# A change to a kernel

A Trainium2 kernel in Tile. Each change is traced through the code before it is run; then its result is given, and at the end why.

## The inputs

From the reference program:

~~~python
D_MODEL = 1024
BATCH = 1
SEQ = 512
DEPTH = 1
MOBA_HEADS = 8
MOBA_HEAD_DIM = 64
MOBA_BLOCK = 256
MOBA_TOPK = 3
MOBA_QCHUNK = 64
SWA_Q_HEADS = 8
SWA_KV_HEADS = 2
SWA_HEAD_DIM = 64
SWA_WINDOW = 128
SWA_BLOCK = 128
MEM_HEADS = 4
MEM_HEAD_DIM = 128
MEM_LEN = 256
NUM_BUCKETS = 32
MAX_EXACT = NUM_BUCKETS // 2
REL_MAX_DISTANCE = 128
N_SELF_HEADS = MOBA_HEADS + SWA_Q_HEADS
FFN_HIDDEN = 2816
CONV_WIDTH = 3
RMS_EPS = 1e-6
MOBA_W = MOBA_HEADS * MOBA_HEAD_DIM
SWA_QW = SWA_Q_HEADS * SWA_HEAD_DIM
SWA_KVW = SWA_KV_HEADS * SWA_HEAD_DIM
MEM_W = MEM_HEADS * MEM_HEAD_DIM
IN_SPLITS = (MOBA_W, MOBA_W, MOBA_W, SWA_QW, SWA_KVW, SWA_KVW, MEM_W, D_MODEL, D_MODEL, D_MODEL)
IN_WIDTH = 3 * MOBA_W + SWA_QW + 2 * SWA_KVW + MEM_W + 3 * D_MODEL
kernel_name = "hybrid_moba_swa_mem_convffn"
_drawn_inputs = setup_inputs
def setup_inputs(seed: int = 0) -> dict:
    key = jax.random.key(seed)
    ks = jax.random.split(key, 20)
    L, D, F = DEPTH, D_MODEL, FFN_HIDDEN
    return {
        "x": _normal(ks[0], (BATCH, SEQ, D), 1.0),
        "mem": _normal(ks[1], (BATCH, MEM_LEN, D), 1.0),
        "norm_mix_pre": 1.0 + _normal(ks[2], (L, D), 0.05),
        "norm_mix_post": 1.0 + _normal(ks[3], (L, D), 0.05),
        "norm_ffn_pre": 1.0 + _normal(ks[4], (L, D), 0.05),
        "norm_ffn_post": 1.0 + _normal(ks[5], (L, D), 0.05),
        "norm_mem": 1.0 + _normal(ks[6], (L, D), 0.05),
        "w_in": _normal(ks[7], (L, D, IN_WIDTH), D ** -0.5),
        "rel_bias": _normal(ks[8], (NUM_BUCKETS, N_SELF_HEADS), 0.3),
        "swa_sinks": _normal(ks[9], (L, SWA_Q_HEADS), 1.0),
        "w_mem_kv": _normal(ks[10], (L, D, 2 * MEM_W), D ** -0.5),
        "w_branch_moba": _normal(ks[11], (L, MOBA_W, D), MOBA_W ** -0.5),
        "w_branch_swa": _normal(ks[12], (L, SWA_QW, D), SWA_QW ** -0.5),
        "w_branch_mem": _normal(ks[13], (L, MEM_W, D), MEM_W ** -0.5),
        "w_out": _normal(ks[14], (L, D, D), D ** -0.5),
        "w_ffn_up": _normal(ks[15], (L, D, 2 * F), D ** -0.5),
        "ffn_conv_w": _normal(ks[16], (L, CONV_WIDTH, 2 * F), CONV_WIDTH ** -0.5),
        "ffn_conv_b": _normal(ks[17], (L, 2 * F), 0.02),
        "w_ffn_down": _normal(ks[18], (L, F, D), F ** -0.5),
    }
def setup_inputs(seed=0):
    import zlib
    import numpy as np
    out = dict(_drawn_inputs(seed))
    spreads = {}
    factors = {'ffn_conv_b': 3.461}
    for name, (base, spread) in spreads.items():
        noise = np.random.default_rng([zlib.crc32(name.encode()), seed]).standard_normal(out[name].shape)
        drawn = base * np.exp(spread * noise) if base else spread * noise
        out[name] = __import__('jax').numpy.asarray(drawn.astype(out[name].dtype))
    for name, factor in factors.items():
        out[name] = (out[name] * factor).astype(out[name].dtype)
    return out
~~~

## The kernel

This version passes the check below.

~~~python
import math
from contextlib import ExitStack
import numpy as np
import concourse.bass as bass
import concourse.tile as tile
from concourse import mybir
from concourse.masks import make_identity
from concourse._compat import with_exitstack
F32 = mybir.dt.float32
F32R = mybir.dt.float32r
AF = mybir.ActivationFunctionType
ALU = mybir.AluOpType
AX = mybir.AxisListType
PSUM = bass.MemoryType.PSUM
DRAM = bass.MemoryType.DRAM
P = 128
SEQ = 512
D = 1024
KD = D // P
TT = SEQ // P
MEM_LEN = 256
FH = 2816
NF = FH // P
EPS = 1e-6
BIG = 1e30
VLEN = 640
EARLY = 4
NG = 5
NS = 4 * NG
C_QMB, C_KMB, C_VMB, C_QSW, C_KSW, C_QME = 0, 512, 1024, 1536, 2048, 2304
C_GMB, C_GSW, C_GME = 2816, 3840, 4864
@with_exitstack
def tile_hybrid_layer(
    ctx: ExitStack,
    tc: tile.TileContext,
    x, mem, norm_mix_pre, norm_mix_post, norm_ffn_pre, norm_ffn_post, norm_mem,
    w_in, rel_bias, swa_sinks, w_mem_kv, w_branch_moba, w_branch_swa, w_branch_mem,
    w_out, w_ffn_up, ffn_conv_w, ffn_conv_b, w_ffn_down,
    onehot, maskrow, out,
):
    nc = tc.nc
    act, dve, pool, pe, sp = nc.scalar, nc.vector, nc.gpsimd, nc.tensor, nc.sync
    x2, mem2, out2 = x[0], mem[0], out[0]
    win, wkv = w_in[0], w_mem_kv[0]
    cp = ctx.enter_context(tc.tile_pool(name="cp", bufs=1))
    wp = ctx.enter_context(tc.tile_pool(name="wp", bufs=3))
    mp = ctx.enter_context(tc.tile_pool(name="mp", bufs=2))
    pp = ctx.enter_context(tc.tile_pool(name="pp", bufs=2, space=PSUM))
    dr = ctx.enter_context(tc.tile_pool(name="dr", bufs=1, space=DRAM))
    ctx.enter_context(tc.manual_schedule(engines={mybir.EngineType.PE}))
    ap_stack = ExitStack()
    ap = ap_stack.enter_context(tc.tile_pool(name="ap", bufs=2))
    count = [0]
    def T(pool_, shape, dt, tag, bufs=None):
        count[0] += 1
        kw = {} if bufs is None else {"bufs": bufs}
        return pool_.tile(shape, dt, tag=tag, name=f"{tag}_{count[0]}", **kw)
    def PT(tag):
        return T(pp, [P, 512], F32, tag, {"pj": 2, "s": 3, "t": 2, "o": 1}[tag])
    def ring():
        return T(ap, [P, 512], F32R, "r", 23)
    def oring():
        return T(ap, [P, 512], F32R, "oT", 16)
    def tiny(n):
        return T(cp, [P, n], F32, f"tiny{n}", 12)
    def split(hi, lo, src, scale=None, eng=dve):
        if scale is None:
            act.activation(hi, src, AF.Copy)
            eng.tensor_tensor(lo, src, hi.bitcast(F32), op=ALU.subtract)
        else:
            act.activation(hi, src, AF.Copy, scale=scale)
            dve.scalar_tensor_tensor(lo, src, scale, hi.bitcast(F32), op0=ALU.mult, op1=ALU.subtract)
    stream = []
    units = {}
    issued = [0]
    on_pool = set()
    def issue(upto):
        while issued[0] <= min(upto, len(stream) - 1):
            i = issued[0]
            src, into = stream[i]
            k, c = src.shape[0] // P, src.shape[1]
            raw = T(wp, [P, 1024], F32, "raw", 4)
            view = raw[:].rearrange("p (k c) -> p k c", k=k)
            sp.dma_start(view, src.rearrange("(k p) c -> p k c", p=P))
            if into is None:
                dst = [(T(wp, [P, 1024], F32R, "whi", 3)[:], T(wp, [P, 1024], F32R, "wlo", 3)[:])]
            else:
                dst = into()
            hi, lo = [], []
            n = max(1, k // len(dst))
            for j, (a, b) in enumerate(dst):
                a3, b3 = (w.rearrange("p (k c) -> p k c", k=n) for w in (a, b))
                part = view[:, j * n : (j + 1) * n, :] if k > 1 else view[:, :, j * c // len(dst) : (j + 1) * c // len(dst)]
                split(a3, b3, part, eng=pool if i in on_pool else dve)
                hi += [a3[:, q, :] for q in range(n)]
                lo += [b3[:, q, :] for q in range(n)]
            units[i] = (hi, lo)
            issued[0] += 1
    def block(src, into=None):
        stream.append((src, into))
        return len(stream) - 1
    def unit(i, ahead=2):
        issue(i + ahead)
        return units[i]
    def mm3(ps, wh, wl, xh, xl, start, stop):
        pe.matmul(ps, wh, xh, start=start, stop=False)
        pe.matmul(ps, wh, xl, start=False, stop=False)
        pe.matmul(ps, wl, xh, start=False, stop=stop)
    def product(idx, c0, act_h, act_l, kc, evac, n=SEQ, every=2, ahead=2):
        u = unit(idx, ahead)
        ps = PT("pj")
        for k in range(kc):
            mm3(ps[:, 0:n], u[0][k][:, c0 : c0 + P], u[1][k][:, c0 : c0 + P], act_h(k), act_l(k), k == 0, k == kc - 1)
            if (k + 1) % every == 0:
                if k == kc - 1:
                    evac(ps)
                yield
    class Filler:
        def __init__(self):
            self.tasks = []
            self.at = 0
            self.gen = None
        def add(self, name, *args, **kw):
            self.tasks.append((name, lambda: product(*args, **kw)))
        def add_gen(self, name, make):
            self.tasks.append((name, make))
        def step(self, n):
            for _ in range(n):
                for p_ in pending:
                    p_[0] += 1
                while self.at < len(self.tasks):
                    if self.gen is None:
                        self.gen = self.tasks[self.at][1]()
                    try:
                        next(self.gen)
                        break
                    except StopIteration:
                        self.gen = None
                        self.at += 1
        def until(self, name):
            last = max(i for i, t in enumerate(self.tasks) if t[0] == name)
            while self.at <= last:
                self.step(1)
    fill = Filler()
    pending = []
    def later(f):
        pending.append([0, f])
    def flush(age=2):
        while pending and pending[0][0] >= age:
            pending.pop(0)[1]()
    col = lambda c: block(win[:, c : c + P])
    def merge_blocks(gcol, wb, c2):
        return [col(gcol + (2 * c2 + j) * P) for j in range(2)] + [block(wb[:, c2 * 256 : c2 * 256 + 256])]
    def moba_blocks(pr):
        return [col(c + pr * P) for c in (C_KMB, C_QMB, C_VMB)]
    b_mem = [block(wkv[:, c * P : (c + 1) * P]) for c in range(4)]
    b_mem += [block(wkv[k * 256 : (k + 1) * 256, 512:1024]) for k in range(4)]
    b_qme = [col(C_QME + h * P) for h in range(4)]
    b_ksw, b_vsw = col(C_KSW), col(C_KSW + P)
    b_qsw = [col(C_QSW + pr * P) for pr in range(4)]
    b_gme = [merge_blocks(C_GME, w_branch_mem[0], c2) for c2 in range(4)]
    b_mb = [moba_blocks(0)]
    b_gsw = []
    for pr in range(1, 4):
        b_mb.append(moba_blocks(pr))
        b_gsw.append(merge_blocks(C_GSW, w_branch_swa[0], pr - 1))
    b_gsw.append(merge_blocks(C_GSW, w_branch_swa[0], 3))
    b_gmb = [merge_blocks(C_GMB, w_branch_moba[0], c2) for c2 in range(4)]
    b_up = [None] * (2 * NF)
    def up_block(i, into=None):
        c = i // 2 + NF * (i % 2)
        b_up[i] = block(w_ffn_up[0][:, c * P : (c + 1) * P], into)
    b_out = []
    out_home = {3: ring, 4: oring, 5: oring, 6: oring, 7: oring}
    for k in range(KD):
        home = out_home.get(k)
        b_out.append(block(w_out[0][k * P : (k + 1) * P, :], home and (lambda home=home: [(home()[:], home()[:]) for _ in range(2)])))
    up_block(0, lambda: [tuple(T(mp, [P, 1280], F32R, "P", 2)[:, 0:1024] for _ in range(2))])
    up_block(1, lambda: [tuple(T(ap, [P, 512], F32R, "pt", 5)[:] for _ in range(2)) for _ in range(2)])
    for i in range(2, 2 * NF):
        up_block(i)
    on_pool.update(b_mem[:3] + b_up[:3])
    issue(0)
    mem_t = []
    for t in range(2):
        mem_t.append([T(mp, [P, 512], F32, "mx", 8)[:] for _ in range(2)])
        for h in range(2):
            sp.dma_start(mem_t[t][h], mem2[t * P : (t + 1) * P, h * 512 : (h + 1) * 512])
    gains = T(mp, [P, 512], F32, "gt", 2)
    for j, g in enumerate((norm_mem, norm_mix_pre, norm_ffn_pre)):
        act.dma_start(gains[8 * j : 8 * j + 8, 0:P], g[0].rearrange("(k p) -> k p", p=P))
    ident = T(cp, [P, P], F32, "ident")
    make_identity(nc, ident)
    mhalf = T(cp, [P, 4], F32, "mhalf")
    pool.memset(mhalf[:], -0.5)
    def root(ss, r=None):
        v, r = tiny(1), tiny(1) if r is None else r
        dve.scalar_tensor_tensor(v[:], ss[:, 0:1], EPS, ss[:, 1:2], op0=ALU.add, op1=ALU.add)
        pool.tensor_tensor(r[:], v[:], mhalf[:, 0:1], op=ALU.pow)
        return r
    def rstd(halves, r=None):
        ss = tiny(2)
        junk = [T(mp, [P, 512], F32, "o", 3) for _ in range(2)]
        act.activation(junk[0][:], halves[0], AF.Square, scale=1.0 / math.sqrt(D), accum_out=ss[:, 0:1])
        dve.scalar_tensor_tensor(junk[1][:], halves[1], 1.0 / D, halves[1], op0=ALU.mult, op1=ALU.mult, accum_out=ss[:, 1:2])
        return root(ss, r)
    def norm_rows(halves):
        r = rstd(halves)
        dve.tensor_scalar(halves[0], halves[0], r[:], None, op0=ALU.mult)
        act.activation(halves[1], halves[1], AF.Copy, scale=r[:])
    def transposed(rows, k, tag, hi, lo, gcol):
        ps = PT(tag)
        n = len(rows) * P
        for t, halves in enumerate(rows):
            pe.transpose(ps[:, t * P : (t + 1) * P], halves[k // 4][:, (k % 4) * P : (k % 4 + 1) * P], ident[:])
        split(hi, lo, ps[:, 0:n], gam[:, gcol + k : gcol + k + 1])
    psg = PT("t")
    pe.transpose(psg[:, 0:24], gains[0:24, 0:P], ident[0:24, 0:24])
    gam = T(cp, [P, 24], F32, "gam")
    dve.tensor_copy(gam[:], psg[:, 0:24])
    crow = ffn_conv_w.rearrange("l t (c p) -> (l t c) p", p=P)
    brow = ffn_conv_b.rearrange("l (c p) -> (l c) p", p=P)
    memT = [oring() for _ in range(KD)]
    mem_h = lambda k: memT[k][:, 0:MEM_LEN]
    mem_l = lambda k: memT[k][:, MEM_LEN:SEQ]
    k_me, v_me = {}, []
    mem_sc = [T(cp, [P, 1], F32, f"mem_sc{t}") for t in range(2)]
    mem_r = T(mp, [P, 512], F32, "gt", 2)
    ones = mem_r[:, MEM_LEN : MEM_LEN + P]
    pool.memset(ones, 1.0)
    def mem_rows():
        ps = PT("o")
        for t in range(2):
            diag = T(mp, [P, 512], F32, "op", 2)
            dve.tensor_scalar(diag[:, 0:P], ident[:], rstd(mem_t[t], mem_sc[t])[:], None, op0=ALU.mult)
            pe.matmul(ps[:, t * P : (t + 1) * P], ones, diag[:, 0:P], start=True, stop=True)
        dve.tensor_copy(mem_r[:, 0:MEM_LEN], ps[:, 0:MEM_LEN])
    def scaled(ps):
        vs = T(mp, [P, 512], F32, "o", 3)
        dve.tensor_tensor(vs[:, 0:MEM_LEN], ps[:, 0:MEM_LEN], mem_r[:, 0:MEM_LEN], op=ALU.mult)
        return vs
    def keep_k_me(h):
        def f(ps):
            vs = scaled(ps)
            kt = ring()
            split(kt[:, 0:MEM_LEN], kt[:, MEM_LEN:SEQ], vs[:, 0:MEM_LEN])
            k_me[h] = kt
        return f
    def values_mem():
        banks = [PT("t") for _ in range(2)]
        for k in range(KD):
            u = unit(b_mem[4 + k // 2], 2)
            for t in range(2):
                xh, xl = mem_h(k)[:, t * P : (t + 1) * P], mem_l(k)[:, t * P : (t + 1) * P]
                pe.matmul(banks[t][:], xh, u[0][k % 2], start=k == 0, stop=False)
                pe.matmul(banks[t][:], xh, u[1][k % 2], start=False, stop=False)
                pe.matmul(banks[t][:], xl, u[0][k % 2], start=False, stop=k == KD - 1)
            if k == KD - 1:
                for t in range(2):
                    vh, vl = ring(), ring()
                    split(vh[:], vl[:], banks[t][:], mem_sc[t][:])
                    v_me.append((vh, vl))
            yield
    mem_turn = lambda k: transposed(mem_t, k, "ststs"[k % 5], mem_h(k), mem_l(k), 0)
    for h in range(4):
        fill.add(f"kme{h}", b_mem[h], 0, mem_h, mem_l, KD, keep_k_me(h), n=MEM_LEN, every=2 if h else 1, ahead=2 if h else 0)
    for k in range(5):
        mem_turn(k)
    for k in range(5, KD):
        fill.step(1)
        mem_turn(k)
    mem_rows()
    fill.until("kme0")
    issue(3)
    x_t = []
    for t in range(TT):
        if t < 2:
            x_t.append([T(mp, [P, 512], F32, "mx", 8)[:] for _ in range(2)])
        else:
            xt = T(mp, [P, 1280], F32, "P", 2)
            x_t.append([xt[:, 0:512], xt[:, 512:1024]])
        for h in range(2):
            sp.dma_start(x_t[t][h], x2[t * P : (t + 1) * P, h * 512 : (h + 1) * 512])
    fill.add_gen("vme", values_mem)
    for t in range(TT):
        fill.until(f"kme{max(0, t - 1)}")
        norm_rows(x_t[t])
    fill.until("kme3")
    hTh = T(mp, [P, KD, SEQ], F32R, "hT", 2)
    hTl = T(mp, [P, KD, SEQ], F32R, "hT", 2)
    ra, rb_ = T(mp, [P, 512], F32, "op", 2), T(mp, [P, 512], F32, "gt", 2)
    sp.dma_start(ra[:, 0:P], crow[0:P, :])
    sp.dma_start(rb_[0:4, 0:P], crow[P:132, :])
    sp.dma_start(rb_[4:48, 0:P], brow)
    for h in range(4):
        fill.step(1)
        transposed(x_t, 2 * h, "s", hTh[:, 2 * h, :], hTl[:, 2 * h, :], 8)
        fill.step(1)
        transposed(x_t, 2 * h + 1, "s", hTh[:, 2 * h + 1, :], hTl[:, 2 * h + 1, :], 8)
    psc = PT("o")
    pe.transpose(psc[:, 0:P], ra[:, 0:P], ident[:])
    pe.transpose(psc[:, P:176], rb_[0:48, 0:P], ident[0:48, 0:48])
    convw = T(cp, [P, 176], F32, "convw")
    dve.tensor_copy(convw[:], psc[:, 0:176])
    h_h = lambda k: hTh[:, k, :]
    h_l = lambda k: hTl[:, k, :]
    oh = T(mp, [P, 1280], F32, "P", 2)
    sp.dma_start(oh[:, 0:VLEN], onehot)
    rb = T(mp, [P, 512], F32, "o", 3)
    pool.memset(rb[:, 0:P], 0.0)
    sp.dma_start(rb[0:32, 0:16], rel_bias)
    mrow = T(mp, [P, 1280], F32, "P", 2)
    sp.dma_start(mrow[0:16, 0:VLEN], maskrow)
    sink = T(cp, [P, 8], F32, "sink")
    nsink = T(cp, [P, 8], F32, "nsink")
    sp.dma_start(sink[:], bass.AP(tensor=swa_sinks.tensor, offset=swa_sinks.offset, ap=[[0, P], [1, 8]]))
    bvec = dr.tile([16, VLEN], F32, name="bvec")
    def bias_rows():
        for c0, c1 in ((0, 512), (512, VLEN)):
            ps = PT("t")
            pe.matmul(ps[:, 0 : c1 - c0], rb[:, 0:P], oh[:, c0:c1], start=True, stop=True)
            dve.scalar_tensor_tensor(mrow[0:16, c0:c1], ps[0:16, 0 : c1 - c0], -1.0, mrow[0:16, c0:c1], op0=ALU.mult, op1=ALU.add)
        sp.dma_start(bvec[:], mrow[0:16, 0:VLEN])
    bias_tiles = {}
    def bias_tile(head):
        n = 512 if head < 8 else 256
        tb = T(ap, [P, 512], F32, "tb", 2)
        sp.dma_start(tb[:, 0:n], bass.AP(tensor=bvec.tensor, offset=bvec.offset + head * VLEN, ap=[[1, P], [1, n]]))
        bias_tiles[head] = tb
    got = {}
    def q_pair(name):
        def f(ps):
            qa, qb = ring(), ring()
            for q, s, o in ((qa, 0, 64), (qb, 64, 0)):
                act.activation(q[s : s + 64], ps[s : s + 64], AF.Copy, scale=-0.125)
                dve.scalar_tensor_tensor(q[o : o + 64], ps[s : s + 64], -0.125, q[s : s + 64].bitcast(F32), op0=ALU.mult, op1=ALU.subtract)
            got[name] = (qa, qb)
        return f
    def k_pair(name):
        def f(ps):
            res = []
            pr_ = ps[:, ::-1]
            for s, o in ((0, 64), (64, 0)):
                kh, kl = ring(), ring()
                act.activation(kh[s : s + 64], pr_[s : s + 64], AF.Copy)
                dve.tensor_tensor(kl[s : s + 64], pr_[s : s + 64], kh[s : s + 64].bitcast(F32), op=ALU.subtract)
                act.activation(kh[o : o + 64], kh[s : s + 64].bitcast(F32), AF.Copy)
                dve.tensor_copy(kl[o : o + 64], kl[s : s + 64].bitcast(F32))
                res.append((kh, kl))
            got[name] = res
        return f
    def v_pair(name):
        def f(ps):
            vs = T(mp, [P, 512], F32, "o", 3)
            act.activation(vs[:], ps[:, ::-1], AF.Copy)
            def turn():
                pt = PT("s")
                for b in range(TT):
                    pe.transpose(pt[:, b * P : (b + 1) * P], vs[:, b * P : (b + 1) * P], ident[:])
                p3 = pt[:].rearrange("p (b c) -> p b c", b=TT)
                res = []
                for j in range(2):
                    v3 = ring()[:].rearrange("p (b c) -> p b c", b=TT)
                    split(v3[:, :, 0:64], v3[:, :, 64:128], p3[:, :, j * 64 : (j + 1) * 64])
                    res.append(v3)
                got[name] = res
            later(turn)
        return f
    def normalize(pt_, offs, sums):
        rc = tiny(4)
        dve.reciprocal(rc[:], sums[:])
        for i, (o, n) in enumerate(offs):
            dve.tensor_scalar(pt_[:, o : o + n], pt_[:, o : o + n], rc[:, i : i + 1], None, op0=ALU.mult)
    def transpose_out(blocks):
        n = len(blocks) * P
        ps = PT("t")
        for i, b in enumerate(blocks):
            pe.transpose(ps[:, i * P : (i + 1) * P], b, ident[:])
        hi = T(ap, [P, 512], F32R, "pt", 5)
        lo = T(ap, [P, 512], F32R, "pt", 5)
        split(hi[:, 0:n], lo[:, 0:n], ps[:, 0:n])
        return hi, lo
    def pv(po, v3, b, o0, pair, m0, n, first=False, last=False):
        pe.matmul(po[:, o0 : o0 + n], v3[:, 3 - b, :], pair[0][:, m0 : m0 + n], start=first, stop=False, skip_group_check=True)
        pe.matmul(po[:, o0 : o0 + n], v3[:, 3 - b, :], pair[1][:, m0 : m0 + n], start=False, stop=last, skip_group_check=True)
    def o_half(po, opair, s):
        tmp = T(mp, [P, 512], F32, "o", 3)
        act.activation(tmp[0:64], po[64:128], AF.Copy)
        dve.tensor_tensor(opair[s : s + 64], po[0:64], tmp[0:64], op=ALU.add)
    def o_split(src):
        oh_, ol_ = oring(), oring()
        split(oh_[:], ol_[:], src)
        return oh_, ol_
    def self_scores(q, kk, i, k0, n, tb, dst, limit, mn, sm):
        ps = PT("s")
        for j in range(2):
            pe.matmul(ps[:, 0:n], q[:, i * P : (i + 1) * P], kk[j][:, k0 : k0 + n], start=j == 0, stop=j == 1)
        dve.tensor_tensor_reduce(dst, ps[:, 0:n], tb[:, 0:n], 1.0, limit, ALU.add, ALU.min, mn[:, i : i + 1])
        act.activation(dst, dst, AF.Exp, bias=mn[:, i : i + 1], scale=-1.0, accum_out=sm[:, i : i + 1])
    def moba_head(head, q, kk, v3, opair, s0):
        offs = [(0, 128), (128, 256), (384, 384), (768, 512)]
        p_ = T(mp, [P, 1280], F32, "P", 2)
        mn, sm = tiny(4), tiny(4)
        blk = lambda i, b: p_[:, offs[i][0] + (i - b) * P : offs[i][0] + (i - b + 1) * P]
        def score(i):
            o, n = offs[i]
            self_scores(q, kk, i, 512 - n, n, bias_tiles[head], p_[:, o : o + n], 3e38, mn, sm)
        for i in (3, 2, 1):
            score(i)
        yield
        score(0)
        normalize(p_, offs, sm)
        yield
        t0 = transpose_out([blk(i, 0) for i in range(4)])
        t1 = transpose_out([blk(1, 1), blk(2, 1), blk(3, 1), blk(3, 3)])
        yield
        po = PT("o")
        pv(po, v3, 0, 0, t0, 0, 512, first=True)
        t2 = transpose_out([blk(2, 2), blk(3, 2)])
        pv(po, v3, 1, 128, t1, 0, 384)
        pv(po, v3, 3, 384, t1, 384, 128)
        yield
        pv(po, v3, 2, 256, t2, 0, 256, last=True)
        o_half(po, opair, s0)
        yield
    def swa_head(head, q, kk, v3, opair, s0):
        offs = [(0, 128), (128, 256), (384, 256), (640, 256)]
        p_ = T(mp, [P, 1280], F32, "P", 2)
        mn, sm, es = tiny(4), tiny(4), tiny(4)
        blk = lambda i, b: p_[:, offs[i][0] + (i - b) * P : offs[i][0] + (i - b + 1) * P]
        def score(i):
            o, n = offs[i]
            self_scores(q, kk, i, (3 - i) * P, n, bias_tiles[8 + head], p_[:, o : o + n], nsink[:, head : head + 1], mn, sm)
        for i in (3, 2, 1):
            score(i)
        yield
        score(0)
        act.activation(es[:], mn[:], AF.Exp, bias=sink[:, head : head + 1])
        dve.tensor_tensor(sm[:], sm[:], es[:], op=ALU.add)
        normalize(p_, offs, sm)
        yield
        t0 = transpose_out([blk(0, 0), blk(1, 0), blk(2, 2), blk(3, 2)])
        t1 = transpose_out([blk(1, 1), blk(2, 1), blk(3, 3)])
        yield
        po = PT("o")
        pv(po, v3, 0, 0, t0, 0, 256, first=True)
        pv(po, v3, 2, 256, t0, 256, 256)
        pv(po, v3, 1, 128, t1, 0, 256)
        pv(po, v3, 3, 384, t1, 256, 128, last=True)
        o_half(po, opair, s0)
        yield
    def mem_head(h, q, kt, out_):
        qh, ql = q
        p_ = T(mp, [P, 1280], F32, "P", 2)
        mn, sm = tiny(4), tiny(4)
        for g in range(2):
            ps = PT("s")
            for j in range(2):
                isl = slice((2 * g + j) * P, (2 * g + j + 1) * P)
                dst = ps[:, j * 256 : (j + 1) * 256]
                pe.matmul(dst, qh[:, isl], kt[:, 0:256], start=True, stop=False)
                pe.matmul(dst, qh[:, isl], kt[:, 256:512], start=False, stop=False)
                pe.matmul(dst, ql[:, isl], kt[:, 0:256], start=False, stop=True)
            dve.tensor_reduce(mn[:, 2 * g : 2 * g + 2], ps[:].rearrange("p (a b) -> p a b", a=2), axis=AX.X, op=ALU.min)
            for j in range(2):
                i = 2 * g + j
                act.activation(p_[:, i * 256 : (i + 1) * 256], ps[:, j * 256 : (j + 1) * 256], AF.Exp, bias=mn[:, i : i + 1], scale=-1.0, accum_out=sm[:, i : i + 1])
            yield
        normalize(p_, [(i * 256, 256) for i in range(4)], sm)
        pts = [transpose_out([p_[:, i * 256 + b * P : i * 256 + (b + 1) * P] for i in range(4)]) for b in range(2)]
        yield
        po = PT("o")
        for b in range(2):
            mm3(po[:], v_me[b][0][:, h * P : (h + 1) * P], v_me[b][1][:, h * P : (h + 1) * P], pts[b][0][:], pts[b][1][:], b == 0, b == 1)
        out_.append(o_split(po[:]))
        yield
    def drive(gen, steps):
        for n in steps:
            next(gen)
            fill.step(n)
            flush()
        assert next(gen, None) is None
    merged, mT, gates = [], [], {}
    def add_merge(branch, c2, blocks, oT):
        def gate(j):
            def f(ps):
                g = T(mp, [P, 512], F32, "gt", 2)
                act.activation(g[:], ps[:], AF.Tanh, scale=0.5)
                gates[j] = g
            return f
        def mix(j):
            def f(ps):
                g, c = gates[j], 2 * c2 + j
                if branch == 0:
                    m = T(mp, [P, 512], F32, "mx", 8)
                    merged.append(m)
                    dve.scalar_tensor_tensor(m[:], g[:], 1.0, ps[:], op0=ALU.add, op1=ALU.mult)
                else:
                    dve.scalar_tensor_tensor(g[:], g[:], 1.0, ps[:], op0=ALU.add, op1=ALU.mult)
                    pool.tensor_tensor(merged[c][:], merged[c][:], g[:], op=ALU.add)
                if branch == 2:
                    mh, ml = ring(), ring()
                    split(mh[:], ml[:], merged[c][:], 0.5)
                    mT.append((mh, ml))
            return f
        for j in range(2):
            fill.add(f"gate{branch}_{2 * c2 + j}", blocks[j], 0, h_h, h_l, KD, gate(j))
        for j in range(2):
            fill.add(f"mix{branch}_{2 * c2 + j}", blocks[2], j * P, lambda k: oT[k][0][:], lambda k: oT[k][1][:], 4, mix(j))
    o_me, o_sw, o_mb = [], [], []
    def q_mem(h):
        def f(ps):
            qh, ql = ring(), ring()
            split(qh[:], ql[:], ps[:], -1.0 / math.sqrt(128.0))
            got[f"qme{h}"] = (qh, ql)
        return f
    add = lambda name, idx, evac: fill.add(name, idx, 0, h_h, h_l, KD, evac)
    for h in range(4):
        add(f"qme{h}", b_qme[h], q_mem(h))
    add("ksw", b_ksw, k_pair("ksw"))
    add("vsw", b_vsw, v_pair("vsw"))
    for pr in range(4):
        add(f"qsw{pr}", b_qsw[pr], q_pair(f"qsw{pr}"))
    fill.until("qme0")
    flush(0)
    fill.until("qme1")
    bias_rows()
    for h in range(4):
        fill.until(f"qme{h}")
        drive(mem_head(h, got[f"qme{h}"], k_me[h], o_me), (2, 3, 2, 1))
    bias_tile(8)
    dve.tensor_scalar(nsink[:], sink[:], -1.0, None, op0=ALU.mult)
    for c2 in range(4):
        add_merge(0, c2, b_gme[c2], o_me)
    def add_moba(pr):
        for nm, idx, kind in zip("kqv", b_mb[pr], (k_pair, q_pair, v_pair)):
            add(f"{nm}mb{pr}", idx, kind(f"{nm}mb{pr}"))
    add_moba(0)
    for pr in range(4):
        fill.until(f"qsw{pr}")
        flush(0)
        opair = T(mp, [P, 512], F32, "op", 2)
        for j in range(2):
            h = 2 * pr + j
            bias_tile(8 + h + 1 if h < 7 else 0)
            drive(swa_head(h, got[f"qsw{pr}"][j], got["ksw"][h // 4], got["vsw"][h // 4], opair, 64 * j), (2, 3, 2, 0))
        o_sw.append(o_split(opair[:]))
    for pr in range(1, 4):
        add_moba(pr)
        add_merge(1, pr - 1, b_gsw[pr - 1], o_sw)
    add_merge(1, 3, b_gsw[3], o_sw)
    for c2 in range(4):
        add_merge(2, c2, b_gmb[c2], o_mb)
    for pr in range(4):
        fill.until(f"vmb{pr}")
        if len(pending):
            fill.step(2)
            flush(0)
            fill.step(1)
        opair = T(mp, [P, 512], F32, "op", 2)
        for j in range(2):
            h = 2 * pr + j
            if h < 7:
                bias_tile(h + 1)
            drive(moba_head(h, got[f"qmb{pr}"][j], got[f"kmb{pr}"][j], got[f"vmb{pr}"][j], opair, 64 * j), (2, 3, 2, 1, 0))
        o_mb.append(o_split(opair[:]))
    fill.until("mix2_7")
    gpost = [T(ap, [P, 512], F32, "tb", 2) for _ in range(2)]
    for h in range(2):
        sp.dma_start(gpost[h][:], bass.AP(tensor=norm_mix_post.tensor, offset=norm_mix_post.offset + h * 512, ap=[[0, P], [1, 512]]))
    x1 = {}
    h1l = T(mp, [P, KD, SEQ], F32R, "hT", 2)
    h1h = T(mp, [P, KD, SEQ], F32R, "hT", 2)
    def residual(t):
        x1[t] = [T(mp, [P, 512], F32, "mx", 8) for _ in range(2)]
        for h in range(2):
            sp.dma_start(x1[t][h][:], x2[t * P : (t + 1) * P, h * 512 : (h + 1) * 512])
    def post_norm(banks, gain):
        ss = tiny(2)
        ys = []
        for h in range(2):
            junk = T(mp, [P, 512], F32, "o", 3)
            act.activation(junk[:], banks[h], AF.Square, scale=1.0 / math.sqrt(D), accum_out=ss[:, h : h + 1])
            if h:
                r = root(ss)
            y = T(mp, [P, 512], F32, "gt" if h else "op", 2)
            dve.tensor_tensor(y[:], banks[h], gain[h][:], op=ALU.mult)
            ys.append(y)
        return r, ys
    def mix_norm(t, banks):
        r, ys = post_norm([b[:] for b in banks], gpost)
        for h in range(2):
            dve.scalar_tensor_tensor(x1[t][h][:], ys[h][:], r[:], x1[t][h][:], op0=ALU.mult, op1=ALU.add)
        r2 = rstd([a[:] for a in x1[t]])
        for h in range(2):
            dve.tensor_scalar(ys[h][:], x1[t][h][:], r2[:], None, op0=ALU.mult)
        return [y[:] for y in ys]
    def h1_turn(half, rows, k, tag):
        c = slice(half * 256, half * 256 + 256)
        transposed(rows, k, tag, h1h[:, k, c], h1l[:, k, c], 16)
    def out_block(banks, k, t):
        hs, ls = units[b_out[k]]
        a = slice(t * P, (t + 1) * P)
        mh, ml = mT[k]
        for h in range(2):
            wh, wl = (w[h] if len(w) == 2 else w[0][:, h * 512 : (h + 1) * 512] for w in (hs, ls))
            st, end = k == 0, k == KD - 1
            pe.matmul(banks[h][:], mh[:, a], wh, start=st, stop=False)
            pe.matmul(banks[h][:], mh[:, a], wl, start=False, stop=False)
            pe.matmul(banks[h][:], ml[:, a], wh, start=False, stop=end)
    rows = [[], []]
    banks = [[PT(tg) for tg in tags] for tags in ("ss", "tt")]
    for k in range(KD):
        issue(b_out[k] + 2)
        out_block(banks[0], k, 0)
        if k < KD - 2:
            out_block(banks[1], k, 1)
        if 2 <= k < 2 + TT:
            residual(k - 2)
    rows[0].append(mix_norm(0, banks[0]))
    for k in range(KD - 2, KD):
        out_block(banks[1], k, 1)
    rows[0].append(mix_norm(1, banks[1]))
    last = [[PT("pj"), PT("pj")], [PT(tg) for tg in "so"]]
    for t in range(2, TT):
        for k in range(KD):
            out_block(last[t - 2], k, t)
            if t == TT - 1:
                h1_turn(0, rows[0], k, "t")
        rows[1].append(mix_norm(t, last[t - 2]))
    turn1 = lambda k: h1_turn(1, rows[1], k, "totstoto"[k])
    early = {}
    for i in range(EARLY):
        ps = PT("s" if i < 2 else "pj")
        u = units[b_up[i]] if i < 2 else unit(b_up[i], 1)
        for k in range(KD):
            mm3(ps[:, 0:256], u[0][k], u[1][k], h1h[:, k, 0:256], h1l[:, k, 0:256], k == 0, k == KD - 1)
            if i == EARLY - 1 and k >= KD - 3:
                turn1(k - (KD - 3))
        early[i] = (ps, u)
    turn1(3)
    ap_stack.close()
    fp = ctx.enter_context(tc.tile_pool(name="fp", bufs=2))
    c_tile = lambda: T(fp, [P, 512], F32, "c", 4)
    c_next = [c_tile()]
    gpair = [T(fp, [P, 4, 2, 256], F32, "G", NG) for _ in range(NG)]
    gsum = [T(fp, [P, 3, 512], F32, "S", NG - 1)[:] for _ in range(NG - 1)]
    grest = T(fp, [P, NF - NS, SEQ], F32, "gN", 1)
    def quarters(d):
        return [[gpair[d][:, 2 * c + r].rearrange("p j c -> p (j c)") for r in range(2)] for c in range(2)]
    def sums(d):
        (a11, a12), (a21, a22) = quarters(d)
        s1, s2, s4 = (gsum[d][:, i, :] for i in range(3))
        pool.tensor_tensor(s1, a21, a22, op=ALU.subtract)
        pool.tensor_tensor(s2, s1, a11, op=ALU.subtract)
        pool.tensor_tensor(a21, a11, a21, op=ALU.subtract)
        pool.tensor_tensor(s4, a12, s2, op=ALU.add)
    def up_products(i):
        if i in early:
            ps, u = early[i]
            a = 256
        else:
            u = unit(b_up[i])
            ps = PT("t" if i < EARLY + 2 else "pj")
            a = 0
        for k in range(KD):
            mm3(ps[:, a:512], u[0][k], u[1][k], h1h[:, k, a:512], h1l[:, k, a:512], k == 0, k == KD - 1)
            yield ps
    def conv(i, ps):
        ch = i // 2 + NF * (i % 2)
        c = c_next.pop() if c_next else c_tile()
        act.activation(c[:], ps[:], AF.Identity, scale=convw[:, 88 + ch : 89 + ch], bias=convw[:, 132 + ch : 133 + ch])
        dve.scalar_tensor_tensor(c[:, 1:512], ps[:, 0:511], convw[:, 44 + ch : 45 + ch], c[:, 1:512], op0=ALU.mult, op1=ALU.add)
        dve.scalar_tensor_tensor(c[:, 2:512], ps[:, 0:510], convw[:, ch : ch + 1], c[:, 2:512], op0=ALU.mult, op1=ALU.add)
        return c
    for f in range(NF):
        if f == 0:
            for k, banks in enumerate(zip(up_products(0), up_products(1))):
                if k + 4 < KD:
                    turn1(k + 4)
            issue(b_up[EARLY + 1])
        else:
            banks = [list(up_products(2 * f))[-1]]
        cg = conv(2 * f, banks[0])
        act.activation(cg[:], cg[:], AF.Gelu_apprx_tanh)
        if f:
            banks.append(list(up_products(2 * f + 1))[-1])
            issue(b_up[min(2 * f + 3, 2 * NF - 1)])
        cv = conv(2 * f + 1, banks[1])
        if f < NS:
            halves2 = lambda ap: ap.rearrange("p (c n) -> p c n", c=2)
            pool.tensor_tensor(gpair[f // 4][:, f % 2 :: 2, f % 4 // 2, :], halves2(cg[:]), halves2(cv[:]), op=ALU.mult)
        else:
            pool.tensor_tensor(grest[:, f - NS, :], cg[:], cv[:], op=ALU.mult)
        if f < NS - 4 and f % 4 == 3:
            sums(f // 4)
    gffn = [T(fp, [P, 512], F32, "gffn", 2) for _ in range(2)]
    for h in range(2):
        sp.dma_start(gffn[h][:], bass.AP(tensor=norm_ffn_post.tensor, offset=norm_ffn_post.offset + h * 512, ap=[[0, P], [1, 512]]))
    wd = w_ffn_down[0]
    bank = {t: [PT(tg) for tg in tags] for t, tags in ((0, "st"), (1, "st"), (2, ("s", "pj")), (3, ("o", "pj")))}
    big = [T(mp, [P, KD * SEQ], F32, "hT", 2) for _ in range(2)]
    part = [b[:, q * 1024 : (q + 1) * 1024] for b in big for q in range(4)]
    raw2, last_chain = part[0:5], part[5]
    gsum.append(big[1][:, 2048 : 2048 + 1536].rearrange("p (a c) -> p a c", c=512))
    sums(NG - 1)
    keep = [T(mp, [P, 1280], F32, "P", 2) for _ in range(2)]
    s_ = [t[:, 0:512] for t in keep]
    z5 = [t[:, 512:1024] for t in keep]
    u2 = [c_tile()[:] for _ in range(2)]
    chain = {}
    def quarter(d, r, c):
        return wd[d * 512 : (d + 1) * 512, c * 512 : (c + 1) * 512].rearrange("(j r p) c -> r p j c", j=2, r=2)[r]
    two = lambda ap: ap.rearrange("p (j c) -> p j c", j=2)
    def add_in(tile_, d, r, c):
        pool.dma_start(two(tile_), quarter(d, r, c), accum_op=ALU.add)
    seq = [(n, d) for n in (1, 5, 6, 3, 7, 4) for d in range(NG)]
    seq += [(0, k) for k in range(NS, NF)] + [(2, d) for d in range(NG)]
    def fetch_down(i):
        n, d = seq[i]
        if n == 1:
            chain[d] = T(wp, [P, 1024], F32, "raw", 4)[:] if d < 4 else last_chain
            sp.dma_start(two(chain[d]), quarter(d, 0, 0))
        elif n == 3:
            act.dma_start(two(raw2[d]), quarter(d, 1, 1))
        elif n == 2:
            sp.dma_start(two(chain[d]), quarter(d, 1, 0))
        elif n == 0:
            sp.dma_start(raw2[d - NS], wd[d * P : (d + 1) * P, :])
    ready = {}
    fetched = [0]
    def prepare(i):
        while fetched[0] <= min(i + 3, len(seq) - 1):
            fetch_down(fetched[0])
            fetched[0] += 1
        n, d = seq[i]
        if n == 0:
            q = d - NS
            w = raw2[q]
            both = [T(fp, [P, 1536], F32R, "S", NG - 1) for _ in range(2)]
            wh, wl = (b[:, 0:1024] for b in both)
            xh, xl = (b[:, 1024:1536] for b in both)
            x = grest[:, q, :]
        else:
            w = raw2[d] if n in (3, 7) else chain[d]
            wh, wl = T(wp, [P, 1024], F32R, "whi", 3)[:], T(wp, [P, 1024], F32R, "wlo", 3)[:]
            xh, xl = T(fp, [P, 512], F32R, "xh", 3)[:], T(fp, [P, 512], F32R, "xl", 3)[:]
            (a11, a12), (a21, a22) = quarters(d)
            s1, s2, s4 = (gsum[d][:, q, :] for q in range(3))
            x = {1: a11, 2: a12, 3: s4, 4: a22, 5: s1, 6: s2, 7: a21}[n]
        split(wh, wl, w)
        split(xh, xl, x)
        if n in (1, 5):
            add_in(chain[d], d, *{1: (0, 1), 5: (1, 1)}[n])
        elif n == 3:
            add_in(raw2[d], d, 0, 1)
        elif n == 7:
            add_in(chain[d], d, 1, 0)
        ready[i] = (wh, wl, xh, xl)
    prepared = [0]
    def upto(i):
        while prepared[0] <= min(i, len(seq) - 1):
            prepare(prepared[0])
            prepared[0] += 1
    def down3(ps, xh, xl, wh, wl, st, end):
        pe.matmul(ps[:], xh, wh, start=st, stop=False, skip_group_check=True)
        pe.matmul(ps[:], xh, wl, start=False, stop=False, skip_group_check=True)
        pe.matmul(ps[:], xl, wh, start=False, stop=end, skip_group_check=True)
    def rest(t, h, end=True):
        c, a = slice(h * 512, (h + 1) * 512), slice(t * P, (t + 1) * P)
        for i in range(NG * 6, NG * 6 + NF - NS):
            wh, wl, xh, xl = ready[i]
            k = seq[i][1]
            down3(bank[t][h], xh[:, a], xl[:, a], wh[:, c], wl[:, c], k == NS and t > 1 and h == 1, end and k == NF - 1)
    sq = {t: tiny(2) for t in range(TT)}
    scaled_y = {}
    def finish(t, h, src):
        junk = T(mp, [P, 512], F32, "o", 3)
        act.activation(junk[:], src, AF.Square, scale=1.0 / math.sqrt(D), accum_out=sq[t][:, h : h + 1])
        y = T(mp, [P, 512], F32, "gt" if h else "op", 2)
        dve.tensor_tensor(y[:], src, gffn[h][:], op=ALU.mult)
        scaled_y[t, h] = y
    def put(t):
        r = root(sq[t])
        for h in range(2):
            y = scaled_y[t, h]
            dve.scalar_tensor_tensor(y[:], y[:], r[:], x1[t][h][:], op0=ALU.mult, op1=ALU.add)
            (sp if h else act).dma_start(out2[t * P : (t + 1) * P, h * 512 : (h + 1) * 512], y[:])
    into = {1: (0, 0), 2: (0, 0), 5: (0, 1), 3: (0, 1), 6: (2, 0), 7: (2, 0), 4: (2, 0)}
    for i, (n, d) in enumerate(seq):
        upto(i + 2)
        if n == 0:
            if d == NF - 1:
                for t in (2, 3):
                    for h in range(2):
                        rest(t, h)
                        part_ = z5[t - 2] if h else s_[t - 2]
                        dve.tensor_tensor(part_, part_, bank[t][h][:], op=ALU.add)
                        finish(t, h, part_)
                    put(t)
                for t in (0, 1):
                    rest(t, 1)
                    dve.tensor_tensor(u2[t], bank[t][1][:], u2[t], op=ALU.subtract)
                    finish(t, 1, u2[t])
            continue
        wh, wl, xh, xl = ready.pop(i)
        t0, h = into[n]
        last = n == 2 and d == NG - 1
        for j, p in ((0, 0), (1, 0), (0, 1), (1, 1)) if last else ((0, 0), (0, 1), (1, 0), (1, 1)):
            if last and p > j:
                rest(0, 0)
                finish(0, 0, bank[0][0][:])
                put(0)
            a, c = slice(j * 256 + p * P, j * 256 + (p + 1) * P), slice(j * 512, (j + 1) * 512)
            mid = n in (1, 5, 6, 7) and d == NG - 1 and j == 1
            down3(bank[t0 + p][h], xh[:, a], xl[:, a], wh[:, c], wl[:, c], n in (1, 5, 6) and d == 0 and j == 0, mid)
        if d == NG - 1:
            for p in range(2):
                if n == 1:
                    act.activation(s_[p], bank[p][0][:], AF.Copy)
                elif n == 5:
                    dve.tensor_tensor(z5[p], bank[p][1][:], s_[p], op=ALU.subtract)
                elif n == 6:
                    dve.tensor_tensor(u2[p], bank[2 + p][0][:], s_[p], op=ALU.add)
                elif n == 7:
                    dve.tensor_tensor(z5[p], z5[p], bank[2 + p][0][:], op=ALU.subtract)
    rest(1, 0)
    finish(1, 0, bank[1][0][:])
    put(1)
_INS = ["x", "mem", "norm_mix_pre", "norm_mix_post", "norm_ffn_pre", "norm_ffn_post", "norm_mem",
        "w_in", "rel_bias", "swa_sinks", "w_mem_kv", "w_branch_moba", "w_branch_swa", "w_branch_mem",
        "w_out", "w_ffn_up", "ffn_conv_w", "ffn_conv_b", "w_ffn_down"]
_OUTS = [((1, 512, 1024), "float32")]
def _shape_constants():
    c = np.arange(VLEN)
    dist = c - 127
    n = np.maximum(dist, 0)
    nf = np.maximum(n, 1).astype(np.float32)
    large = 16 + (np.log(nf / np.float32(16)) / np.float32(math.log(8.0)) * np.float32(16)).astype(np.int32)
    bucket = np.where(n < 16, n, np.minimum(large, 31))
    onehot = np.zeros((P, VLEN), np.float32)
    onehot[bucket, c] = 1.0
    mask = np.zeros((16, VLEN), np.float32)
    mask[:, dist < 0] = BIG
    mask[8:, dist >= 128] = BIG
    return {"onehot": onehot, "maskrow": mask}
def kernel(**inputs):
    import concourse.bacc as _bacc
    from concourse.bass_utils import run_bass_kernel_spmd as _run
    nc = _bacc.Bacc("TRN2", target_bir_lowering=False, num_devices=1)
    arrays, args = {}, []
    given = {n: np.ascontiguousarray(inputs[n]) for n in _INS}
    given.update(_shape_constants())
    for name, a in given.items():
        arrays[f"in_{name}_dram"] = a
        args.append(nc.dram_tensor(f"in_{name}_dram", a.shape, mybir.dt.from_np(a.dtype), kind="ExternalInput").ap())
    for i, (shape, dtype) in enumerate(_OUTS):
        args.append(nc.dram_tensor(f"out_{i}_dram", shape, mybir.dt.from_np(np.dtype(dtype)), kind="ExternalOutput").ap())
    with tile.TileContext(nc, schedule_with_timeline_sim=True) as tc:
        tile_hybrid_layer(tc, *args)
    r = _run(nc, [arrays], core_ids=[0])
    return r.results[0]["out_0_dram"]
~~~

## The check

Each version is built for the chip and then run in the instruction-level simulator with its race detector on. The run must end, and the outputs must be finite and agree with the reference within bounds. A version can fail by a data race, a semaphore race, a deadlock, NaN or inf, wrong values, a read of memory that it has not written, or a refusal by the build. The simulator fills memory that was never written with NaN and refuses most reads of bytes that still belong to an earlier tile. Tile gives a tile its slot at its first write; tiles of one tag take their slots in the order in which the code first writes them, while other ready work may be reordered; a deadlock over slots is found when the kernel is built.

## Change 1, to the kernel above

~~~diff
--- before.py
+++ after.py
@@ -74,14 +74,20 @@
     units = {}
     issued = [0]
     on_pool = set()
+    raws = {}
+    def fetch(i):
+        src = stream[i][0]
+        k = src.shape[0] // P
+        raws[i] = T(wp, [P, 1024], F32, "raw", 4)
+        sp.dma_start(raws[i][:].rearrange("p (k c) -> p k c", k=k), src.rearrange("(k p) c -> p k c", p=P))
     def issue(upto):
         while issued[0] <= min(upto, len(stream) - 1):
             i = issued[0]
             src, into = stream[i]
             k, c = src.shape[0] // P, src.shape[1]
-            raw = T(wp, [P, 1024], F32, "raw", 4)
-            view = raw[:].rearrange("p (k c) -> p k c", k=k)
-            sp.dma_start(view, src.rearrange("(k p) c -> p k c", p=P))
+            if i not in raws:
+                fetch(i)
+            view = raws.pop(i)[:].rearrange("p (k c) -> p k c", k=k)
             if into is None:
                 dst = [(T(wp, [P, 1024], F32R, "whi", 3)[:], T(wp, [P, 1024], F32R, "wlo", 3)[:])]
             else:
@@ -153,8 +159,7 @@
         return [col(gcol + (2 * c2 + j) * P) for j in range(2)] + [block(wb[:, c2 * 256 : c2 * 256 + 256])]
     def moba_blocks(pr):
         return [col(c + pr * P) for c in (C_KMB, C_QMB, C_VMB)]
-    b_mem = [block(wkv[:, c * P : (c + 1) * P]) for c in range(4)]
-    b_mem += [block(wkv[k * 256 : (k + 1) * 256, 512:1024]) for k in range(4)]
+    b_mem = [block(wkv[k * 256 : (k + 1) * 256, c : c + 512]) for c in (0, 512) for k in range(4)]
     b_qme = [col(C_QME + h * P) for h in range(4)]
     b_ksw, b_vsw = col(C_KSW), col(C_KSW + P)
     b_qsw = [col(C_QSW + pr * P) for pr in range(4)]
@@ -179,18 +184,36 @@
     up_block(1, lambda: [tuple(T(ap, [P, 512], F32R, "pt", 5)[:] for _ in range(2)) for _ in range(2)])
     for i in range(2, 2 * NF):
         up_block(i)
-    on_pool.update(b_mem[:3] + b_up[:3])
-    issue(0)
-    mem_t = []
-    for t in range(2):
-        mem_t.append([T(mp, [P, 512], F32, "mx", 8)[:] for _ in range(2)])
-        for h in range(2):
-            sp.dma_start(mem_t[t][h], mem2[t * P : (t + 1) * P, h * 512 : (h + 1) * 512])
-    gains = T(mp, [P, 512], F32, "gt", 2)
-    for j, g in enumerate((norm_mem, norm_mix_pre, norm_ffn_pre)):
-        act.dma_start(gains[8 * j : 8 * j + 8, 0:P], g[0].rearrange("(k p) -> k p", p=P))
+    on_pool.update([b_mem[3], b_mem[4]] + b_up[:3])
     ident = T(cp, [P, P], F32, "ident")
     make_identity(nc, ident)
+    opening = ExitStack()
+    opening.enter_context(tc.manual_schedule(engines={mybir.EngineType.DVE, mybir.EngineType.Activation}))
+    mem_t = [[T(mp, [P, 512], F32, "mx", 8)[:] for _ in range(2)] for _ in range(2)]
+    gains = T(mp, [P, 512], F32, "gt", 2)
+    first = [T(wp, [P, 1024], dt, tag, n) for dt, tag, n in ((F32, "raw", 4), (F32R, "whi", 3), (F32R, "wlo", 3))]
+    halves = [slice(0, 512), slice(512, 1024)]
+    def mem_rows_in(eng, t, h):
+        eng.dma_start(mem_t[t][h], mem2[t * P : (t + 1) * P, halves[h]])
+    sp_first = lambda k: wkv[k * P : (k + 1) * P, 0:512]
+    act.dma_start(gains[0:8, 0:P], norm_mem[0].rearrange("(k p) -> k p", p=P))
+    for t in range(2):
+        mem_rows_in(sp, t, 0)
+    for k in range(2):
+        sp.dma_start(first[0][:, halves[k]], sp_first(k))
+    for t in range(2):
+        mem_rows_in(sp, t, 1)
+    for i in range(1, 4):
+        fetch(i)
+    for j, g in enumerate((norm_mix_pre, norm_ffn_pre)):
+        sp.dma_start(gains[32 + 8 * j : 40 + 8 * j, 0:P], g[0].rearrange("(k p) -> k p", p=P))
+    issued[0] = 1
+    units[0] = tuple([w[:, c] for c in halves] for w in first[1:])
+    warm = PT("o")
+    def keep_warm(n):
+        for _ in range(n):
+            pe.transpose(warm[:, 0:P], ident[:], ident[:])
+    keep_warm(19)
     mhalf = T(cp, [P, 4], F32, "mhalf")
     pool.memset(mhalf[:], -0.5)
     def root(ss, r=None):
@@ -215,9 +238,9 @@
             pe.transpose(ps[:, t * P : (t + 1) * P], halves[k // 4][:, (k % 4) * P : (k % 4 + 1) * P], ident[:])
         split(hi, lo, ps[:, 0:n], gam[:, gcol + k : gcol + k + 1])
     psg = PT("t")
-    pe.transpose(psg[:, 0:24], gains[0:24, 0:P], ident[0:24, 0:24])
+    pe.transpose(psg[:, 0:8], gains[0:8, 0:P], ident[0:8, 0:8])
     gam = T(cp, [P, 24], F32, "gam")
-    dve.tensor_copy(gam[:], psg[:, 0:24])
+    dve.tensor_copy(gam[:, 0:8], psg[:, 0:8])
     crow = ffn_conv_w.rearrange("l t (c p) -> (l t c) p", p=P)
     brow = ffn_conv_b.rearrange("l (c p) -> (l c) p", p=P)
     memT = [oring() for _ in range(KD)]
@@ -228,12 +251,15 @@
     mem_r = T(mp, [P, 512], F32, "gt", 2)
     ones = mem_r[:, MEM_LEN : MEM_LEN + P]
     pool.memset(ones, 1.0)
+    diags = []
+    def mem_row_scale(t):
+        diag = T(mp, [P, 512], F32, "op", 2)
+        dve.tensor_scalar(diag[:, 0:P], ident[:], rstd(mem_t[t], mem_sc[t])[:], None, op0=ALU.mult)
+        diags.append(diag)
     def mem_rows():
         ps = PT("o")
         for t in range(2):
-            diag = T(mp, [P, 512], F32, "op", 2)
-            dve.tensor_scalar(diag[:, 0:P], ident[:], rstd(mem_t[t], mem_sc[t])[:], None, op0=ALU.mult)
-            pe.matmul(ps[:, t * P : (t + 1) * P], ones, diag[:, 0:P], start=True, stop=True)
+            pe.matmul(ps[:, t * P : (t + 1) * P], ones, diags[t][:, 0:P], start=True, stop=True)
         dve.tensor_copy(mem_r[:, 0:MEM_LEN], ps[:, 0:MEM_LEN])
     def scaled(ps):
         vs = T(mp, [P, 512], F32, "o", 3)
@@ -261,17 +287,20 @@
                     split(vh[:], vl[:], banks[t][:], mem_sc[t][:])
                     v_me.append((vh, vl))
             yield
-    mem_turn = lambda k: transposed(mem_t, k, "ststs"[k % 5], mem_h(k), mem_l(k), 0)
-    for h in range(4):
-        fill.add(f"kme{h}", b_mem[h], 0, mem_h, mem_l, KD, keep_k_me(h), n=MEM_LEN, every=2 if h else 1, ahead=2 if h else 0)
-    for k in range(5):
+    mem_turn = lambda k: transposed(mem_t, k, "tto"[k % 3], mem_h(k), mem_l(k), 0)
+    kbank = [PT(tg) for tg in ("s", "s", "pj", "pj")]
+    def keys_mem(k):
+        u = units[b_mem[k // 2]]
+        for h in range(4):
+            c = slice(h * P, (h + 1) * P)
+            mm3(kbank[h][:, 0:MEM_LEN], u[0][k % 2][:, c], u[1][k % 2][:, c], mem_h(k), mem_l(k), k == 0, k == KD - 1)
+    for k in range(4):
         mem_turn(k)
-    for k in range(5, KD):
-        fill.step(1)
-        mem_turn(k)
-    mem_rows()
-    fill.until("kme0")
-    issue(3)
+        if k < 2:
+            split(*(w[:, halves[k]] for w in (first[1], first[2], first[0])))
+        elif k == 2:
+            issue(1)
+    keep_warm(8)
     x_t = []
     for t in range(TT):
         if t < 2:
@@ -281,22 +310,43 @@
             x_t.append([xt[:, 0:512], xt[:, 512:1024]])
         for h in range(2):
             sp.dma_start(x_t[t][h], x2[t * P : (t + 1) * P, h * 512 : (h + 1) * 512])
+    for k in range(KD):
+        if k == KD - 1:
+            mem_rows()
+        keys_mem(k)
+        if k < 4:
+            mem_turn(k + 4)
+        if k in (1, 3):
+            issue(k // 2 + 2)
+        if k == 4:
+            psg2 = PT("t")
+            pe.transpose(psg2[:, 0:16], gains[32:48, 0:P], ident[32:48, 32:48])
+            dve.tensor_copy(gam[:, 8:24], psg2[:, 0:16])
+        if k in (3, 4):
+            mem_row_scale(k - 3)
+        if k in (5, 6):
+            norm_rows(x_t[k - 5])
+    issue(4)
+    norm_rows(x_t[2])
+    for h in range(2):
+        keep_k_me(h)(kbank[h])
+    issue(5)
+    for h in range(2, 4):
+        keep_k_me(h)(kbank[h])
+    norm_rows(x_t[3])
+    opening.close()
     fill.add_gen("vme", values_mem)
-    for t in range(TT):
-        fill.until(f"kme{max(0, t - 1)}")
-        norm_rows(x_t[t])
-    fill.until("kme3")
+    fill.step(2)
     hTh = T(mp, [P, KD, SEQ], F32R, "hT", 2)
     hTl = T(mp, [P, KD, SEQ], F32R, "hT", 2)
     ra, rb_ = T(mp, [P, 512], F32, "op", 2), T(mp, [P, 512], F32, "gt", 2)
     sp.dma_start(ra[:, 0:P], crow[0:P, :])
     sp.dma_start(rb_[0:4, 0:P], crow[P:132, :])
     sp.dma_start(rb_[4:48, 0:P], brow)
-    for h in range(4):
-        fill.step(1)
-        transposed(x_t, 2 * h, "s", hTh[:, 2 * h, :], hTl[:, 2 * h, :], 8)
-        fill.step(1)
-        transposed(x_t, 2 * h + 1, "s", hTh[:, 2 * h + 1, :], hTl[:, 2 * h + 1, :], 8)
+    for k in range(KD):
+        transposed(x_t, k, "s", hTh[:, k, :], hTl[:, k, :], 8)
+        if k < KD - 2:
+            fill.step(1)
     psc = PT("o")
     pe.transpose(psc[:, 0:P], ra[:, 0:P], ident[:])
     pe.transpose(psc[:, P:176], rb_[0:48, 0:P], ident[0:48, 0:48])
~~~

### Trace

1. The diff, hunk by hunk.
   - `raws`/`fetch(i)`: the load of tag "raw" (4 slots) is separated from `issue`, which pops `raws[i]`.
   - `b_mem`: eight row blocks of `wkv`, each [256, 512], first columns 0:512 and then 512:1024.
   - Opening: `opening` puts DVE and Activation in manual order. New DMA order, `first` (raw, whi, wlo), `gains` at rows 0:8 and 32:48, `warm = PT("o")`, `keep_warm(19)`.
   - `psg`: 8 columns now. The other 16 columns of `gam` come later.
   - `mem_row_scale`: `diag` ("op", 2 slots) is split from `mem_rows`.
   - Keys: `mem_turn` uses tags `"tto"[k % 3]`, `kbank` takes s, s, pj, pj, and `keys_mem(k)` and `keep_warm(8)` are added.
   - Main loop of KD trips, then `keep_k_me`, `norm_rows`, `opening.close()`, and a reshaped transposition of x.

2. Weight units. `stream[0]` is [256, 512], so k = 2 and c = 512, giving 1024 columns per raw tile. `first[0][:, halves[k]]` gets rows k*128 for k = 0, 1, the same layout. `units[0]` gives two 512-wide hi slices and two lo slices. `issued[0] = 1` skips unit 0, whose split is done by hand after `mem_turn(0)` and `mem_turn(1)`. Raw slots: `first`, then units 1, 2, 3, four in all. Unit 4 is fetched by `issue(4)`, after unit 0's split. Closed by `if i not in raws: fetch(i)`.

3. whi/wlo, 3 slots each. Unit 0 is written at k = 0, 1, unit 1 by `issue(1)` at k = 2, unit 2 by `issue(2)` in main trip k = 1. Unit 3 comes from `issue(3)` at trip k = 3 and needs unit 0's slot, whose last readers are `keys_mem(0)` and `keys_mem(1)`, earlier in PE order. Unit 4 needs unit 1's slot, read by `keys_mem(2)` and `keys_mem(3)`, also earlier. Unit 5 needs unit 2's, read by trips 4 and 5. No cycle there.

4. Gains. Does any read touch unwritten rows? `psg` reads rows 0:8, loaded by `act.dma_start(gains[0:8, ...])`. `psg2` reads rows 32:48, loaded as 32:40 and 40:48. Rows 8:32 are never read. `ident[32:48, 32:48]` is a 16x16 identity starting at partition 32, the same row group as the data, and the Trainium skill's tensor engine page allows starts at 0/32/64/96. `gam[:, 8:24]` is written at trip 4, and its first reader is `transposed(x_t, ..., 8)` later. `mem_turn` reads `gam[:, k]` only for k < 8. Closed.

5. PSUM tags: pj 2, s 3, t 2, o 1, eight banks. `kbank` holds two s and two pj until `keep_k_me`. Each of the four accumulations has its own bank, so one group's start does not clear another's bits. The remaining turns need t, t and o.

6. Tag "o", one slot. The tiles in code order:
   - o#1 is `warm = PT("o")`, first written by `keep_warm(19)`: 19 times `pe.transpose(warm[:, 0:P], ident[:], ident[:])`.
   - `psg` uses t and does not matter here.
   - `for k in range(4): mem_turn(k)` with `"tto"[k % 3]`: k = 0 → t, k = 1 → t, k = 2 → o, k = 3 → t.
   - So o#2 is the `ps` of `mem_turn(2)`, first written by its `pe.transpose(ps[:, t * P : ...])`.
   - After that loop, `keep_warm(8)` writes `warm`, which is o#1, eight more times.

7. Can o#1 and o#2 live in one slot in that order? `PT` gives tag "o" a `bufs` of 1, so o#2 obtains its slot only when o#1 has been released. The release of a tile depends on all of its accessors, and the accessors of `warm` include the eight transposes of `keep_warm(8)`. The first write of o#2 is a TensorE instruction, and so is each of those eight.

8. Could the scheduler move `keep_warm(8)` ahead of `mem_turn(2)`? The kernel enters `tc.manual_schedule(engines={mybir.EngineType.PE})` near its top, so TensorE keeps code order. In that order `mem_turn(2)` and `mem_turn(3)` come before `keep_warm(8)`. The first transpose of `mem_turn(2)` waits for the release of `warm`. The release waits for `keep_warm(8)`, which stands behind that transpose on the same engine. That is a cycle.

9. Does something else break it? `warm` is bound once; no second `PT("o")` is given to it between the two calls, and the closure reads the same tile. `keep_warm(8)` runs unconditionally, outside the `for k in range(4)` loop. The tag's count is not overridden: `{"pj": 2, "s": 3, "t": 2, "o": 1}[tag]`. Nothing frees the slot early, and no other engine accesses `warm`. The cycle stands on every schedule.

10. Would it instead show as a write to another tile's bytes? That would need o#2 to receive the slot while `warm` still has pending accessors. The release is computed from all accessors, so the slot is not handed over. The stall comes first, while slots are assigned during the build.

11. The remaining "o" uses up to `psc`: `mem_turn(5)` at trip 1, `mem_rows` before `keys_mem(7)`, then `psc`. Each earlier tile there is fully read by ACT and DVE splits (or by the copy into `mem_r`) standing before the next "o" tile's users. `mem_rows` reads `diags[0]` and `diags[1]`, made at trips 3 and 4. No cycle in these.

12. Tag "t": `psg`, turns 0, 1, 3, 4, 6, 7, then `psg2`, then the two `values_mem` banks. Each is released by its split or copy, in code order before later needs. Turn 4 runs at trip 0 and turn 7 at trip 3, ahead of `keys_mem(4)` and `keys_mem(7)`, so `memT` is written before each read.

13. Tags in `mp`: "mx" takes four `mem_t` halves plus four halves of x_t[0], x_t[1], eight in all. "gt" has `gains` and `mem_r`, and `rb_` waits for `gains`, whose last read is `psg2`. "op" has the two diags, and `ra` waits for `mem_rows`. Closed.

14. DVE and ACT in code order: `norm_rows` for x_t[0] and x_t[1] at trips 5 and 6 waits only on DMAs. `keep_k_me` for heads 0 to 3 waits on `keys_mem(7)` and on `mem_r`, written by `mem_rows` in trip 7. Unit 4 is split on the Pool engine by its lo subtraction, with hi on ACT. No wait on a later DVE or ACT instruction is seen.

15. Filler steps: `fill.step(2)` plus six more in the x loop give 8, the number of `values_mem` yields, so all of its products and splits are emitted before `psc`. `unit(b_mem[4 + k // 2], 2)` finds units 4 and 5 issued and issues later ones in order. Nothing suspicious.

16. Weighing: one fault found, in the opening. The one-slot "o" tile `warm` is written again by `keep_warm(8)` after `mem_turn(2)` has claimed the next "o" tile, with TensorE in manual order. It does not depend on timing, and it is met when the builder assigns slots, before any value could be computed. The forecast is a deadlock over the slot of tag "o", reported by the build.

Verdict before the run: it deadlocks (chance of passing: 4 in 100).

### Result

The version deadlocked.

~~~text
DeadlockException: Deadlock detected!
Tile o_34_160 (needed by I-161, InstMatmult from kernel.py::238) is waiting for a slot of tag 'o' of pool 'pp' (bufs=1); all of that tag's slots are held by o_13_104.
Tile gt_106_447 (needed by I-449, InstDMACopy from kernel.py::344) is waiting for a slot of tag 'gt' of pool 'mp' (bufs=2); all of that tag's slots are held by gt_27_140, gt_6_85.
Tile P_130_574 (needed by I-575, InstDMACopy from kernel.py::358) is waiting for a slot of tag 'P' of pool 'mp' (bufs=2); all of that tag's slots are held by P_42_190, P_43_193.
Tile raw_86_396 (needed by I-397, InstDMACopy from kernel.py::82) is waiting for a slot of tag 'raw' of pool 'wp' (bufs=4); all of that tag's slots are held by raw_10_96, raw_11_98, raw_12_100, raw_74_369.
If the tiles on a line above must be live at the same time, raise bufs= for their tag or give some of them another tag.
  line 909, in kernel: with tile.TileContext(nc, schedule_with_timeline_sim=True) as tc:
~~~

## Trying a fix

Steps 6 to 8 found it: o_13_104 is `warm`, and o_34_160, first written by I-161, is the bank of `mem_turn(2)`. The waits on gt, P and raw are likely downstream. Each `keep_warm` call needs a bank of its own, taken in TensorE order.

~~~diff
--- before.py
+++ after.py
@@ -210,6 +210,6 @@
     issued[0] = 1
     units[0] = tuple([w[:, c] for c in halves] for w in first[1:])
-    warm = PT("o")
     def keep_warm(n):
+        warm = PT("o")
         for _ in range(n):
             pe.transpose(warm[:, 0:P], ident[:], ident[:])
~~~

The first bank now ends with 19 transposes, so `mem_turn(2)` can take the slot. The 8 transposes wait for its split, which stands earlier in ACT and DVE order, and `mem_turn(5)` follows them. No bank is added to the eight. The risk is a second fault hidden by the deadlock, in the manual ACT and DVE order or the gain rows at partition 32; counts of raw, whi, gt and op appear to close. Chance of passing: 88 in 100.

The patched version passed the check.

The run confirms that the one-slot cycle is gone, and the check found no second fault behind it; the patched version was not run on a chip. The patch cures the fault, but the eight transposes now wait for `mem_turn(2)`'s split. "Each `keep_warm` call needs a bank of its own" is too strong: by the code, one tile of tag "s" would serve both calls, since `kbank` takes two of its three slots.

## Why change 1 failed

The deciding rule is that a tile's release depends on all its accessors, a later write included; it comes from the description of Tile, and the build agrees with it. Before the change the opening turns used only tags "s" and "t", and the first PSUM tile of tag "o" was the bank of `mem_rows`. No "o" tile was written again after a later one had asked for the slot.

On a chip. The build stops while the instructions are being ordered, so no program exists and nothing reaches a chip.

The trace in hindsight. Steps 6 to 8 decided it, and they hold.

One side remark is false. Step 14 says that `norm_rows` for the first two x tiles "waits only on DMAs". It calls `rstd`, whose `root` computes `r` with `pool.tensor_tensor(..., op=ALU.pow)`, and both scalings in `norm_rows` read that `r`; its "tiny" tiles and the junk tiles of `mp` need slots as well.

The result settles step 10's doubt: the stall is reported during the build, before any overwrite. The patched version passed with the other slot and unit counts of the opening unchanged, which supports steps 2, 3, 12 and 13.

To carry over. When a later call accesses a tile again, list every first write of a tile of the same tag between its first and last access. With one slot, such a write closes a cycle if the last access must come after it, as it must when both stand on one engine in manual order. With more slots, this needs every slot to be held by a tile whose release must come after that write.
